# A change to a kernel

A Trainium2 kernel in raw Bass. Each change is traced through the code before it is run; then its result is given, and at the end why.

## The inputs

From the reference program:

~~~python
D_MODEL = 1024
BATCH = 1
SEQ = 512
DEPTH = 2
N_MIX_HEADS = 16
HEAD_DIM = D_MODEL // N_MIX_HEADS
N_HEADS_DIL = 6
DILATED_PAIRS = ((128, 1), (512, 4), (2048, 16))
N_HEADS_DIFF = 4
DIFF_QK_DIM = HEAD_DIM // 2
N_HEADS_SB = 6
D_MIX = (N_HEADS_DIL + N_HEADS_DIFF + N_HEADS_SB) * HEAD_DIM
IN_SIZES = (N_HEADS_DIL * HEAD_DIM,) * 3 + (N_HEADS_DIFF * 2 * DIFF_QK_DIM,) * 2 + (N_HEADS_DIFF * HEAD_DIM,) + (N_HEADS_SB * HEAD_DIM,) * 3
D_IN = sum(IN_SIZES)
D_FF = 2816
Q_BLOCK = 128
NORM_EPS = 1e-6
N_NORMS = 6
D_MIX_2 = D_MODEL
HG_WIDTH = D_MIX_2 // 2
HG_HEAD_DIM = 128
HG_HEADS = HG_WIDTH // HG_HEAD_DIM
HG_CHUNK = 64
NSA_WIDTH = D_MIX_2 - HG_WIDTH
NSA_HEAD_DIM = 64
NSA_HEADS = NSA_WIDTH // NSA_HEAD_DIM
NSA_KV_GROUPS = 2
NSA_HPG = NSA_HEADS // NSA_KV_GROUPS
CMP_BLOCK = 32
CMP_STRIDE = 16
CMP_HIDDEN = 128
SLC_BLOCK = 64
SLC_TOPK = 16
SLC_LOCAL = 2
WINDOW = 512
Q_BLOCK_2 = 64
N_BUCKETS = 32
MAX_DISTANCE = 128
ALPHA = (2.0 * DEPTH) ** 0.25
def setup_inputs(seed=0):
    out = dict(first_inputs(seed))
    for name, value in second_inputs(seed + 1).items():
        if name != "x":
            out[name + "_2"] = value
    return out
def setup_inputs(seed=0):
    import zlib
    import numpy as np
    out = dict(_drawn_inputs(seed))
    spreads = {}
    factors = {'diff_subln_gain': 3.321,
     'hg_lb_param_2': 4.544,
     'hg_norm_w_2': 8.0,
     'cmp_pos_k_2': 64.0,
     'cmp_pos_v_2': 47.011,
     'rel_bias_2': 8.0}
    for name, (base, spread) in spreads.items():
        noise = np.random.default_rng([zlib.crc32(name.encode()), seed]).standard_normal(out[name].shape)
        drawn = base * np.exp(spread * noise) if base else spread * noise
        out[name] = __import__('jax').numpy.asarray(drawn.astype(out[name].dtype))
    for name, factor in factors.items():
        out[name] = (out[name] * factor).astype(out[name].dtype)
    return out
~~~

## The kernel

This version passes the check below. Parts that the changes do not touch are left out, as marked.

~~~python
from contextlib import ExitStack
import math
import numpy as np
import concourse.bass as bass
from concourse import mybir
F32 = mybir.dt.float32
F32R = mybir.dt.float32r
BF16 = mybir.dt.bfloat16
ALU = mybir.AluOpType
ACT = mybir.ActivationFunctionType
AX_X = mybir.AxisListType.X
P = 128
S = 512
NT = S // P
D = 1024
KD = D // P
FF = 2816
KF = FF // P
DEPTH = 2
NSLOT = 2
WIDE = KD * P
# ... lines 22 to 29 left out
DH = 64
# ... lines 31 to 34 left out
NSA = 8
# ... lines 36 to 50 left out
def build(nc, t):
    ctx = ExitStack()
    with ctx:
        bank = [ctx.enter_context(nc.psum_tensor(f"bank{i}", [P, 512], F32)) for i in range(8)]
# ... lines 55 to 59 left out
        xT = at("xT", 0, [P, KD, S])
        yT = at("yT", 4096, [P, KD, S])
        hH = at("hH", 8192, [P, KD, S], F32R)
        hL = at("hL", 12288, [P, KD, S], F32R)
        ring = at("ring", 16384, [P, NSLOT, WIDE])
# ... lines 65 to 68 left out
        mats = at("mats", 26112, [P, 7, P])
        matsb = at("matsb", 27008, [P, 2, P], BF16)
        M = 27136
        guH = at("guH", M, [P, KF, S], F32R)
# ... lines 73 to 80 left out
        MW = ((nc.sbuf_usable_end - base) // 4 - M - S) // 16 * 16
# ... lines 82 to 84 left out
        acc = at("acc", M + MW, [P, S])[:, :]
        mix = at("mix", M, [P, MW])
        projT = mix[:, 0:16 * S].rearrange("p (c s) -> p c s", c=16)
        nsem = {}
        def sem(name):
            nsem[name] = ctx.enter_context(nc.semaphore(name))
            return nsem[name]
        slot_in = [sem(f"slot_in{i}") for i in range(NSLOT)]
        w_hi = sem("w_hi")
        w_lo = sem("w_lo")
        slots_done = sem("slots_done")
# ... lines 96 to 98 left out
        xsq_ready = sem("xsq_ready")
        xsq_summed = sem("xsq_summed")
        acc_steps = sem("acc_steps")
        stat_ready = sem("stat_ready")
        g_scaled = sem("g_scaled")
        h_hi = sem("h_hi")
# ... lines 105 to 107 left out
        g_free = sem("g_free")
        span_in = sem("span_in")
        silu_ready = sem("silu_ready")
        sq_ready = sem("sq_ready")
        sq_used = sem("sq_used")
# ... lines 113 to 115 left out
        x_ready = sem("x_ready")
        h_ready = sem("h_ready")
        par_in = sem("par_in")
# ... lines 119 to 121 left out
        x_in = [sem(f"x_in{i}") for i in range(4)]
        bias_out = ctx.enter_context(nc.semaphore("bias_out"))
# ... lines 124 to 149 left out
        y_done = sem("y_done")
# ... lines 151 to 154 left out
        c_ready = sem("c_ready")
# ... lines 156 to 161 stand in the diff
        c_sum = sem("c_sum")
        e_ready = sem("e_ready")
        e_sq = sem("e_sq")
        v_ready = sem("v_ready")
        var_ready = sem("var_ready")
        sub_ready = sem("sub_ready")
        w_in1 = sem("w_in1")
# ... lines 169 to 203 left out
        sq = sc.take(2 * S).rearrange("p (b s) -> p b s", b=2)
        lnv = sc.take(S)
        rs = sc.take(S)
        tmp = sc.take(2 * S).rearrange("p (b s) -> p b s", b=2)
        gnext = small[:, 344:352]
# ... lines 209 to 211 left out
        onesD, blk64, negL, ident, negones = (mats[:, i, :] for i in (MEAN, HEAD_MEAN, NEG_FROM, IDENT, NEG1))
        def slot_sem(eng, n, i=0, per=0):
            eng.wait_ge(slot_in[n % NSLOT], i * (16 * per // NSLOT) + 16 * (n // NSLOT + 1))
        def landed(eng, n, i=0, per=0):
            eng.wait_ge(w_lo, i * per + (n + 1))
        spares = set()
        ahead = set()
        by_vector = set()
        placed = {}
# ... lines 221 to 225 left out
        def parts_of(n, per=0):
            if per == 0 and n in spares:
                return spareH[:, :], spareL[:, :]
            if per == 0 and n in placed:
                return placed[n][0:2]
            if per == 0 and n in ahead:
                return aheadH[:, :], aheadL[:, :]
            return wH[:, n % NSLOT, :], wL[:, n % NSLOT, :]
        def product(eng, out, n, c0, c1, hi, lo, first, last, per=0):
# ... lines 235 to 238 left out
        def load(eng, n, src, width, i=0, per=0):
# ... lines 240 to 242 left out
        def stream(eng, layer, arr, first, count, n0, width):
            def src(k):
                return arr[bass.ds(layer, 1), bass.ds(k, 1), :, 0:width].rearrange("a b p n -> (a b p) n")
            loops = count // NSLOT
            if loops:
                with eng.Fori(0, loops) as i:
                    for k in range(NSLOT):
                        load(eng, n0 + k, src(i * NSLOT + (first + k)), width, i, NSLOT)
            for k in range(loops * NSLOT, count):
                load(eng, n0 + k, src(first + k), width)
# ... lines 253 to 258 left out
        def hi(eng, n, width=WIDE, i=0, per=0):
            if n >= total_slots[0]:
                return
            slot_sem(eng, n, i, per)
            if per:
                eng.wait_ge(slots_done, i * per + (n - NSLOT + 1))
            elif n in placed:
                eng.wait_ge(slots_done, placed[n][2])
            elif n not in spares and n not in ahead and buffer_before(n) >= 0:
                eng.wait_ge(slots_done, buffer_before(n) + 1)
            eng.activation(parts_of(n, per)[0][:, 0:width], ring[:, n % NSLOT, 0:width], ACT.Copy).then_inc(w_hi, 1)
        def lo(eng, n, width=WIDE, i=0, per=0):
            if n >= total_slots[0] or per == 0 and n in by_vector:
                return
            if per == 0 and n - 1 in by_vector:
                eng.wait_ge(w_lo, n)
            eng.wait_ge(w_hi, i * per + (n + 1))
            h, l = parts_of(n, per)
            eng.tensor_tensor(l[:, 0:width], ring[:, n % NSLOT, 0:width], h[:, 0:width],
                              ALU.subtract).then_inc(w_lo, 1)
        total_slots = [3]
        widths = []
        def width(n):
            return widths[n] if n < len(widths) else WIDE
        def los(eng, a, b):
            for n in range(a, b):
                lo(eng, n, width(n))
        def add_squares(eng, r, m, i=0, per=0):
            eng.wait_ge(sq_ready, i * per + (8 * r + m + 1))
            if m == 0:
                eng.tensor_copy(acc, sq[:, 0, :]).then_inc(sq_used, 1)
                return
            if m == KD - 1:
                eng.wait_ge(stat_ready, 2 * r + 2)
                eng.sem_inc(sq_used, 1)
                return
            eng.wait_ge(sq_used, i * per + (8 * r + m + 2))
            eng.tensor_tensor(acc, acc, sq[:, m % 2, :], ALU.add).then_inc(sq_used, 1)
        def sum_x_squares(eng, p):
            eng.wait_ge(xsq_ready, 8 * p + 8)
            eng.tensor_tensor(yT[:, 0:4, :], yT[:, 0:4, :], yT[:, 4:8, :], ALU.add).then_inc(xsq_part, 1)
            eng.wait_ge(xsq_part, 2 * p + 1)
# ... lines 301 to 312 stand in the diff
                for tile in range(NT):
                    eng.matmul(bank[3][:, tile:tile + 1], acc[:, tile * P:(tile + 1) * P],
                               onesD[:, 0:1], start=True, stop=True, skip_group_check=True)
            eng.matmul(bank[6][:, :], onesD, acc, start=True, stop=True).then_inc(stat_ready, 1)
        def act_root(eng, q, eps, on=6):
            if on == 6:
                eng.wait_ge(stat_ready, q + 1)
            else:
                eng.wait_ge(sq_used, 8 * q + 8 + 2)
# ... lines 322 to 343 stand in the diff
                eng.tensor_tensor(hL[:, m, :], xT[:, m, :], hH[:, m, :], ALU.subtract).then_inc(h_ready, 1)
            else:
                eng.scalar_tensor_tensor(hL[:, m, :], xT[:, m, :], gains[:, m:m + 1], hH[:, m, :],
                                         ALU.mult, ALU.subtract).then_inc(h_ready, 1)
# ... lines 348 to 356 left out
        def vector_lo(eng, n):
            eng.wait_ge(w_hi, n + 1)
            eng.wait_ge(w_lo, n)
# ... lines 360 to 365 stand in the diff
                if m < KD:
                    moved(eng, n, m, b)
                if m + 1 < KD:
# ... lines 369 to 375 stand in the diff
                two = [(bank[b][:, :], *(v[:, kc * P:(kc + 1) * P] for v in parts_of(n + u)))
                       for u, b in enumerate(banks)]
                eng.wait_ge(h_hi, h0 + kc + 1)
                for out, a, b in two:
                    eng.matmul(out, a, hH[:, kc, :], start=(kc == 0), stop=False, skip_group_check=True)
                    eng.matmul(out, b, hH[:, kc, :], start=False, stop=False, skip_group_check=True)
                eng.wait_ge(h_ready, h0 + kc + 1)
                for out, a, b in two:
                    mm = eng.matmul(out, a, hL[:, kc, :], start=False, stop=(kc == KD - 1), skip_group_check=True)
# ... lines 385 to 390 stand in the diff
# ... lines 391 to 449 left out
        def pe_ffn(eng, c, n0, h0, free, stat=None, norm=None, halves=None):
            def slot(i, k, u, per=0, banks=None):
                n = n0 + 2 * k + u
                landed(eng, n, i, 4)
                out = bank[k + 2 * u if banks is None else banks[u]]
                for kc in range(KD):
# ... lines 456 to 466 stand in the diff
                for u in range(2):
                    slot(1, 0, u, 4, THIRD_BANKS)
                eng.wait_ge(g_scaled, KF * c + 2)
# ... lines 470 to 517 left out
        def act_y(eng, r, n1, per_tile, m, i=0, per=0):
# ... lines 519 to 521 left out
        def dve_y(eng, r, m, i=0, per=0):
            add_squares(eng, r, m, i, per)
            dst = yT[:, m, :] if per == 0 else yT[:, bass.ds(i * per + m, 1), :].rearrange("p a s -> p (a s)")
            eng.tensor_copy(dst, bank[4 + m % 2][:, :]).then_inc(y_done, 1)
        def dve_ys(eng, r, halves=False):
            dve_y(eng, r, 0)
            with eng.Fori(0, 3) as i:
# ... lines 529 to 535 stand in the diff
                eng.wait_ge(*((half_sq, 1), (sq_ready, 8 * r + 8))[t])
                eng.tensor_copy(yT[:, KD - 1, at], bank[HALF_BANKS[t]][:, at]).then_inc((half_kept, y_done)[t], 1)
# ... lines 538 to 569 left out
# ... lines 570 to 576 stand in the diff
                    eng.wait_ge(slots_done, i * 4 + (n0 + 2 * k + 1))
                    src = bank[k][:, :]
                else:
# ... lines 580 to 588 stand in the diff
                act_root(eng, stat, EPS_RMS)
# ... lines 590 to 601 left out
            with eng.Fori(1 if stat is None else 2, KF // 2) as i:
                for k in range(2):
                    silu(k, i)
                    hi(eng, n0 + 2 * k + 2, WIDE, i, 4)
# ... lines 606 to 612 stand in the diff
                    lo(eng, n0 + 2 + k, WIDE, i, 4)
# ... lines 614 to 616 left out
        def act_leave_halves(eng, n_last, n, r, q, gains):
            def squares(t):
# ... lines 619 to 626 left out
            def high(t, m):
                at = HALVES[t]
                eng.wait_ge(*((half_x, m + 1), (x_ready, m + 1))[t > 0])
                eng.activation(hH[:, m, at], xT[:, m, at], ACT.Copy,
                               scale=gains[:, m:m + 1]).then_inc((half_hi, h_hi)[t > 0], 1)
# ... lines 632 to 653 left out
        def act_down(eng, n1, take, within=None, halves=False):
# ... lines 655 to 669 left out
        def pool_down(eng, n1):
            with eng.Fori(0, KD // 2 - 1) as i:
                for s in range(6):
# ... lines 673 to 682 stand in the diff
            pool_down(eng, n0 + 2 * KF)
# ... lines 684 to 728 left out
        gcol = small[:, 0:48]
# ... lines 730 to 734 left out
        def pe_proj_T(eng, n0, a, z, banks, h0=None, stat=None):
# ... lines 736 to 779 left out
        def pe_proj_N(eng, n0, banks, w=512, per=(2, 2, 2, 2), taken=None, after={}, between={}):
# ... lines 781 to 800 left out
        def dve_proj_N(eng, n0, banks, dst, w=512, slots=4, scale=None):
# ... lines 802 to 815 left out
        stat = sc.take(64)
# ... lines 817 to 1009 left out
        def z_pair(eng, pair, parts=(0, 1, 3, 2)):
# ... lines 1011 to 1131 left out
        def pe_tile(eng, out, n0, per, m, made, parts_h, parts_l, qs=None):
# ... lines 1133 to 1144 left out
        A1, B1 = 5, 3
        A1_MADE = [(o_taken, 3), None, None, (d_out, 2), (d_out, 4)]
        B1_MADE = [(o_taken, 6), (o_taken, 7), (o_taken, 8)]
        def pe_early1(eng, m, qs=None):
# ... lines 1149 to 1156 left out
        def pe_out1(eng):
            n1 = n_out + A1
            for m, qs in ((0, (0, 1)), (1, (0, 1)), (0, (2,)), (1, (2,))) + tuple((m, None) for m in range(2, KD)):
# ... lines 1160 to 1180 stand in the diff
                landed(eng, n0 + m)
# ... lines 1182 to 1185 left out
                                 parts_h[kc], parts_l[kc], kc == 0, kc == KD - 1)
# ... lines 1187 to 1193 stand in the diff
            cuts = [0] + [names.index([n for n in names if n in found][k]) for k in (3, 6, 9)] + [len(names)]
            def clear(eng, quarter):
                mine = names[cuts[quarter]:cuts[quarter + 1]]
                first = 0
                for k in range(1, len(mine) + 1):
                    if k == len(mine) or nsem[mine[k]].num != nsem[mine[k - 1]].num + 1:
                        eng.sem_clear(range(nsem[mine[first]].num, nsem[mine[k - 1]].num + 1))
                        first = k
                for name in mine:
                    if name in found:
                        eng.sem_inc(nsem[name], found[name])
# ... lines 1205 to 1208 left out
            def _(act):
                clear(act, 1)
            @block.vector
            def _(dve):
                clear(dve, 2)
            @block.gpsimd
# ... lines 1215 to 1238 stand in the diff
            def _(sp):
                for m in range(4):
                    if m < 2:
                        load(sp, m, t["first"][m, :, :], WIDE)
# ... lines 1243 to 1256 stand in the diff
                for n, c in enumerate((0, 320)):
                    pe.matmul(bank[4 + n][0:8, 0:320], rb, onehot[:, c:c + 320], start=True, stop=True).then_inc(c_out, 1)
# ... lines 1259 to 1280 stand in the diff
                dve.tensor_copy(negR[:, 0, :], negL)
# ... lines 1282 to 1288 stand in the diff
        FFN_SLOTS = 2 * KF + 3 * KD
        A, B = 2 * KF, 3 * KD
        n_ffn0, n_in = 0, FFN_SLOTS
# ... lines 1292 to 1305 stand in the diff
            with nc.Block() as block:
                @block.sync
                def _(sp):
                    sp.dma_start(small[:, 0:48], of_layer(layer, "gains1")).then_inc(par_in, 16)
# ... lines 1310 to 1316 stand in the diff
                    sp.dma_start(tab1, t["table1"]).then_inc(tab_in, 16)
# ... lines 1318 to 1325 stand in the diff
                    pe_proj_T(pe, n_in, 0, T_FIRST, T_IN, h0=8, stat=1)
                    pe_proj_N(pe, n_in + T_FIRST, V_BANKS[0], after={2: (ln_ready, 3), 3: (r_steps, 1)})
                    pe.wait_ge(tp_free, T_FIRST)
                    pe_proj_N(pe, n_in + T_FIRST + 4, V_BANKS[1], taken=(0, 1, 2, 3))
# ... lines 1330 to 1339 stand in the diff
                    act.wait_ge(par_in, 64)
# ... lines 1341 to 1351 left out
# ... lines 1352 to 1363 stand in the diff
# ... lines 1364 to 1366 left out
                    dve.tensor_reduce(lamtmp[:, 0:2], lamprod, AX_X, ALU.add).then_inc(seq, 1)
# ... lines 1368 to 1374 stand in the diff
                    vector_lo(dve, n_in)
# ... lines 1376 to 1391 left out
# ... lines 1392 to 1398 stand in the diff
# ... lines 1399 to 1401 left out
                def _(pool):
                    pool_ffn(pool, n_ffn0)
                    los(pool, n_in + 2, n_out + 2)
# ... lines 1405 to 1411 stand in the diff
# ... lines 1412 to 1561 left out
        T2_SLOT = (0, 1, 2, 7, 8, 9, 10, 11, 20, 21, 22, 23, 24, 25, 26, 27)
# ... lines 1563 to 1567 left out
        def act_turn(eng, j):
            eng.wait_ge(slots_done, n_in2 + T2_SLOT[j] + 1)
# ... lines 1570 to 1577 stand in the diff
                landed(eng, n)
            for kc in kcs:
                mm = product(eng, bank[turn_bank(j)][:, :], n, kc * P, (kc + 1) * P,
                             hH[:, kc, :], hL[:, kc, :], kc == 0, kc == KD - 1)
            if KD - 1 in kcs:
                mm.then_inc(slots_done, 1)
# ... lines 1584 to 1672 left out
            def update(u):
                h, b = divmod(u, NT)
                if b == NT - 1:
                    return
                if b == 0 and h >= 2:
                    eng.wait_ge(hrs, 2 * h - 3)
                n = 3 * h + b
                if n:
                    eng.wait_ge(st_ready, n)
                else:
                    eng.wait_ge(vp_free, 10)
                eng.matmul(bank[7][:, 0:P], KDE[:, b, h * P:(h + 1) * P], HV[:, b, h * P:(h + 1) * P],
                           start=True, stop=True).then_inc(u_ready, 1)
# ... lines 1686 to 1949 left out
        def pe_early2(eng, m, qs=None):
# ... lines 1951 to 2116 left out
        def dve_sum(eng, q, n1, per_tile, m, i=0, per=0):
# ... lines 2118 to 2127 left out
        def add_output(eng, m, i=0, per=0):
# ... lines 2129 to 2185 left out
        def pool_low(eng, q, h0):
            for m in range(KD):
# ... lines 2188 to 2200 stand in the diff
            sub(0)
            eng.wait_ge(v_ready, q + 1)
            eng.tensor_tensor(rs, bank[7][:, :], lnv, ALU.subtract).then_inc(var_ready, 1)
            sub(1)
            sub(2)
# ... lines 2206 to 2212 stand in the diff
            if third is not None:
# ... lines 2214 to 2222 left out
        def act_x_scaled(eng):
            eng.activation(yT[:, KD - 1, :], xT[:, KD - 1, :], ACT.Copy, scale=ALPHA).then_inc(x_scaled, 1)
        def act_ln(eng, q, b, third, last=False):
            eng.wait_ge(y_done, 8 * q + 8 + 2)
# ... lines 2227 to 2232 stand in the diff
            eng.wait_ge(ln_ready, q + 1)
            eng.activation(norm_rs, lnv, ACT.Exp, scale=-0.5).then_inc(rs_ready, 1)
            for m in range(KD):
                eng.wait_ge(t_ready, 8 * q + m + 1)
                if not last:
                    eng.activation(hH[:, m, :], yT[:, m, :], ACT.Identity, bias=b[:, m:m + 1]).then_inc(h_hi, 1)
                eng.activation(xT[:, m, :], yT[:, m, :], ACT.Identity, bias=b[:, m:m + 1]).then_inc(x_ready, 1)
        n_in2, n_vg = 0, 16
# ... lines 2241 to 2249 stand in the diff
        ahead.update((1, n_ffn2 + 1, n_next2 + 1))
        widths += [WIDE] * n_vg + [c * VG for c in VG_ROWS]
        for layer in range(DEPTH):
            last = layer == DEPTH - 1
            if last:
                total_slots[0] = n_next2
# ... lines 2256 to 2269 stand in the diff
# ... lines 2270 to 2281 left out
                    if last:
                        for m in range(KD):
                            sp.wait_ge(x_ready, 8 + m + 1)
# ... lines 2285 to 2295 stand in the diff
                    pe_compress_out(pe)
# ... lines 2297 to 2312 left out
                    pe_ffn(pe, 0, n_ffn2, 8, ln_free(1), norm=1)
# ... lines 2314 to 2325 stand in the diff
# ... lines 2326 to 2353 left out
                    for m in range(KD - 1):
# ... lines 2355 to 2357 left out
# ... lines 2358 to 2367 stand in the diff
# ... lines 2368 to 2400 left out
# ... lines 2401 to 2414 stand in the diff
# ... lines 2415 to 2426 left out
    mats = np.zeros((7, P, P), np.float32)
    mats[0] = -1.0
    mats[1] = 1.0 / D
    mats[2] = (j // DH == k // DH) / DH
    mats[3] = -1.0 * (j >= k)
    mats[4] = np.eye(P)
    mats[5] = j > k
    mats[6] = np.where(j >= k, -BIG, 0.0)
# ... lines 2435 to 2458 left out
def laid_out(x, norm_gains, w_ffn_gate, w_ffn_up, w_ffn_down, w_in, w_out, diff_lambda, diff_subln_gain, **second):
# ... lines 2460 to 2482 left out
# ... lines 2483 to 2491 stand in the diff
# ... lines 2492 to 2524 left out
        hq, hf, hi, hg, nq, kc, vc, ks, vs, kw, vw, gt = (w_in_2[l][:, c[i]:c[i + 1]] for i in range(12))
# ... lines 2526 to 2535 left out
        ln.append(np.concatenate([by_partition(v[l]) for v in (ln1_g_2, ln1_b_2, ln2_g_2, ln2_b_2)], 1))
# ... lines 2537 to 2550 left out
    t["spread"] = nc.dram_tensor("spread", (P, NSA, 640), F32).ap()
    t["row"] = nc.dram_tensor("row", (NSA, 640), F32).ap()
# ... lines 2553 to 2557 left out
~~~

## The check

Each version is built for the chip and then run in the instruction-level simulator with its race detector on. The run must end, and the outputs must be finite and agree with the reference within bounds. A version can fail by a data race, a semaphore race, a deadlock, NaN or inf, wrong values, a read of memory that it has not written, or a refusal by the build. The simulator fills memory that was never written with NaN and refuses most reads of bytes that still belong to an earlier tile.

## Change 1, to the kernel above

~~~diff
--- before.py
+++ after.py
@@ -156,6 +156,7 @@
         x_scaled = sem("x_scaled")
         mean_out = sem("mean_out")
         mean_kept = sem("mean_kept")
+        centred = sem("centred")
         early_mid = sem("early_mid")
         shift_ready = sem("shift_ready")
         c_sq = sem("c_sq")
@@ -301,12 +302,14 @@
             eng.tensor_tensor(yT[:, 0:2, :], yT[:, 0:2, :], yT[:, 2:4, :], ALU.add).then_inc(xsq_part, 1)
             eng.wait_ge(xsq_part, 2 * p + 2)
             eng.tensor_tensor(acc, yT[:, 0, :], yT[:, 1, :], ALU.add).then_inc(xsq_summed, 1)
-        def pe_stat_out(eng, r):
+        def pe_stat_out(eng, r, before, after, into):
             eng.wait_ge(sq_used, 8 * r + 7 + 2)
             eng.matmul(bank[6][:, :], onesD, acc, start=True, stop=False, skip_group_check=True)
+            keep_warm(eng, before, into, S // 2)
             eng.wait_ge(sq_ready, 8 * r + 8)
             eng.matmul(bank[6][:, :], onesD, sq[:, 1, :], start=False, stop=True,
                        skip_group_check=True).then_inc(stat_ready, 1)
+            keep_warm(eng, after, into)
         def pe_stat_in(eng, p, columns=False):
             eng.wait_ge(xsq_summed, p + 1)
             if columns:
@@ -322,22 +325,13 @@
             eng.activation(lnv, bank[on][:, :], ACT.Ln, bias=eps).then_inc(ln_ready, 1)
             eng.wait_ge(ln_ready, q + 1)
             eng.activation(rs, lnv, ACT.Exp, scale=-0.5).then_inc(rs_ready, 1)
-        def act_split(eng, xr, gains, squares, third=None, early_slot=None):
+        def act_split(eng, xr, gains, fourth):
             for m in range(KD):
-                if early_slot is not None and m == 2:
-                    hi(eng, early_slot)
-                if third is not None and m == KD - 1:
-                    hi(eng, third)
-                if xr is None:
-                    eng.wait_ge(x_in[m // 2], 16 if m // 2 else 32)
-                else:
-                    eng.wait_ge(x_ready, xr + m + 1)
-                if gains is None:
-                    eng.activation(hH[:, m, :], xT[:, m, :], ACT.Copy).then_inc(h_hi, 1)
-                else:
-                    eng.activation(hH[:, m, :], xT[:, m, :], ACT.Copy, scale=gains[:, m:m + 1]).then_inc(h_hi, 1)
-                if squares:
-                    eng.activation(yT[:, m, :], xT[:, m, :], ACT.Square).then_inc(xsq_ready, 1)
+                if m == 4:
+                    hi(eng, fourth)
+                eng.wait_ge(x_ready, xr + m + 1)
+                eng.activation(hH[:, m, :], xT[:, m, :], ACT.Copy, scale=gains[:, m:m + 1]).then_inc(h_hi, 1)
+                eng.activation(yT[:, m, :], xT[:, m, :], ACT.Square).then_inc(xsq_ready, 1)
         def rest(eng, h0, m, gains):
             eng.wait_ge(h_hi, h0 + m + 1)
             if gains is None:
@@ -360,6 +354,7 @@
             h, l = parts_of(n)
             eng.tensor_tensor(l, ring[:, n % NSLOT, :], h, ALU.subtract).then_inc(w_lo, 1)
         def dve_post(eng, q, n, g, third, h0=None, gains=None, b=None):
+            vector_lo(eng, third)
             eng.wait_ge(rs_ready, q + 1)
             scaled(eng, n, 0, g)
             for m in range(KD + 1):
@@ -369,7 +364,7 @@
                     scaled(eng, n, m + 1, g)
                 if m >= 1 and h0 is not None:
                     rest(eng, h0, m - 1, gains)
-            vector_lo(eng, third)
+            vector_lo(eng, third + 1)
         def pair_of(eng, n, h0, banks=(0, 2)):
             landed(eng, n + 1)
             for kc in range(KD):
@@ -385,6 +380,25 @@
                     if kc == KD - 1:
                         mm.then_inc(slots_done, 1)
         THIRD_BANKS = (4, 5)
+        JOINT_BANKS = (0, 2, 1)
+        def joint_of(eng, n, h0, banks):
+            landed(eng, n + len(banks) - 1)
+            for kc in range(KD):
+                eng.wait_ge(h_hi, h0 + kc + 1)
+                for u, b in enumerate(banks):
+                    high, low = (v[:, kc * P:(kc + 1) * P] for v in parts_of(n + u))
+                    eng.matmul(bank[b][:, :], high, hH[:, kc, :], start=(kc == 0), stop=False, skip_group_check=True)
+                    eng.matmul(bank[b][:, :], low, hH[:, kc, :], start=False, stop=False, skip_group_check=True)
+                eng.wait_ge(h_ready, h0 + kc + 1)
+                for u, b in enumerate(banks):
+                    mm = eng.matmul(bank[b][:, :], parts_of(n + u)[0][:, kc * P:(kc + 1) * P], hL[:, kc, :],
+                                    start=False, stop=(kc == KD - 1), skip_group_check=True)
+                    if kc == KD - 1:
+                        mm.then_inc(slots_done, 1)
+        def keep_warm(eng, times, into, columns=S):
+            for _ in range(times):
+                eng.matmul(bank[into][:, 0:columns], ident, mats[:, 0:columns // P, :], start=True, stop=True,
+                           skip_group_check=True)
         HALVES = (slice(0, S // 2), slice(S // 2, S), slice(0, S))
         SPLIT = 3
         HALF_BANKS = (5, 3)
@@ -456,11 +470,12 @@
                     mm = product(eng, out[:, :], n, kc * P, (kc + 1) * P,
                                  hH[:, kc, :], hL[:, kc, :], kc == 0, kc == KD - 1, per)
                 mm.then_inc(slots_done, 1)
-            if n0:
-                eng.wait_ge(g_free, KF * c + 1)
+            eng.wait_ge(g_free, KF * c + 2)
+            if norm is not None:
                 pair_of(eng, n0, h0)
-            eng.wait_ge(g_free, KF * c + 2)
-            slot(0, 1, 0)
+                slot(0, 1, 0)
+            elif n0:
+                joint_of(eng, n0, h0, JOINT_BANKS)
             slot(0, 1, 1)
             if stat is not None:
                 pe_stat_in(eng, stat)
@@ -529,7 +544,10 @@
                 for m in (1, 2):
                     dve_y(eng, r, m, i, 2)
             if not halves:
-                dve_y(eng, r, KD - 1)
+                eng.wait_ge(sq_ready, 8 * r + 8)
+                eng.tensor_copy(yT[:, KD - 1, :], bank[5][:, :]).then_inc(y_done, 1)
+                eng.wait_ge(stat_ready, 2 * r + 2)
+                eng.sem_inc(sq_used, 1)
         def dve_leave_halves(eng, n, r, q, g, h0, gains):
             def kept(t):
                 at = HALVES[t]
@@ -570,7 +588,7 @@
             eng.sem_inc(sq_used, 1)
             chunks(1, 0, SPLIT)
             chunks(2, SPLIT, KD)
-        def act_silu(eng, c, n0, stat=None, third=False):
+        def act_silu(eng, c, n0, stat=None):
             def silu(k, i=0):
                 if stat is None:
                     eng.wait_ge(g_free, i * 2 + (KF * c + k + 1))
@@ -580,9 +598,8 @@
                     eng.wait_ge(g_scaled, i * 2 + (KF * c + k + 1))
                     src = tmp[:, k, :]
                 eng.activation(tmp[:, k, :], src, ACT.Silu).then_inc(silu_ready, 1)
-            if n0 and not third:
-                hi(eng, n0 + 2)
-            hi(eng, n0 + 3)
+            if stat is None:
+                hi(eng, n0 + 3)
             hi(eng, n0 + 4)
             if stat is not None:
                 hi(eng, n0 + 5)
@@ -606,7 +623,7 @@
                     hi(eng, n0 + 2 * k + 3, WIDE, i, 4)
             eng.preload_act_table_set(EXP_LN)
         def pool_silu(eng, n0):
-            for k in range(0 if n0 else 1, 4):
+            for k in range(0 if n0 else 2, 4):
                 lo(eng, n0 + 2 + k)
             with eng.Fori(1, KF // 2) as i:
                 for k in range(4):
@@ -673,10 +690,11 @@
                     lo(eng, n1 + s + 2, WIDE, i, 6)
             for s in range(6):
                 lo(eng, n1 + 3 * (KD - 2) + s + 2, WIDE)
-        def act_ffn(eng, c, r, n0, q, third=False, halves=False):
-            act_silu(eng, c, n0, q, third)
+        def act_ffn(eng, c, r, n0, q, halves=False):
+            act_silu(eng, c, n0, q)
             act_down(eng, n0 + 2 * KF, lambda m, i, per: act_y(eng, r, n0 + 2 * KF, 3, m, i, per), halves=halves)
             if not halves:
+                hi(eng, n0 + FFN_SLOTS + 2)
                 act_root(eng, q + 1, EPS_RMS)
         def pool_ffn(eng, n0):
             pool_silu(eng, n0)
@@ -1160,21 +1178,31 @@
                 if qs is None:
                     eng.wait_ge(y_done, 8 + m + 1)
                 pe_tile(eng, bank[4 + m % 2][:, :], n1, B1, m, B1_MADE, OUT_H[A1:], OUT_L[A1:], qs)
+        OUT_SQ = (3, 7)
         def act_out1(eng):
             for m in range(KD):
                 eng.wait_ge(y_done, 8 + m + 3)
                 eng.wait_ge(sq_used, 8 + m + 1)
-                eng.activation(sq[:, m % 2, :], yT[:, m, :], ACT.Square).then_inc(sq_ready, 1)
-                if m in (1, 4, 6):
-                    hi(eng, n_out + A1 + 2 + (1, 4, 6).index(m))
+                to = bank[OUT_SQ[m % 2]][:, :] if m < KD - 1 else sq[:, 1, :]
+                eng.activation(to, yT[:, m, :], ACT.Square).then_inc(sq_ready, 1)
+                if m in (1, 3, 5, 7):
+                    hi(eng, n_out + A1 + 2 + (1, 3, 5, 7).index(m))
         def dve_out1(eng):
+            def add(m):
+                eng.wait_ge(sq_ready, 8 + m + 1)
+                if m == 0:
+                    eng.tensor_copy(acc, bank[OUT_SQ[0]][:, :]).then_inc(sq_used, 1)
+                    return
+                eng.wait_ge(sq_used, 8 + m + 2)
+                eng.tensor_tensor(acc, bank[OUT_SQ[m % 2]][:, :], acc, ALU.add).then_inc(sq_used, 1)
             eng.wait_ge(early_out, KD)
             for m in range(KD):
+                if m:
+                    add(m - 1)
                 eng.wait_ge(*tile_end(n_out + A1, B1, m, KD - 1))
                 eng.tensor_tensor(yT[:, m, :], bank[4 + m % 2][:, :], early[:, m, :], ALU.add).then_inc(y_done, 1)
-                if m:
-                    add_squares(eng, 1, m - 1)
-            add_squares(eng, 1, KD - 1)
+            eng.wait_ge(stat_ready, 4)
+            eng.sem_inc(sq_used, 1)
         def pe_out(eng, n0, free, made, parts_h, parts_l):
             def col(m):
                 free(eng, m)
@@ -1187,7 +1215,7 @@
                 mm.then_inc(slots_done, 1)
             for m in range(KD):
                 col(m)
-        found = {"slot_in0": 32, "slot_in1": 32, "w_hi": 3, "w_lo": 3, "slots_done": 2, "h_hi": KD, "h_ready": KD,
+        found = {"slot_in0": 48, "slot_in1": 32, "w_hi": 4, "w_lo": 4, "slots_done": 3, "h_hi": KD, "h_ready": KD,
                  "xsq_ready": KD, "g_free": 2, "sq_used": 2, "y_done": 2}
         def start_layer(block):
             names = sorted(nsem, key=lambda name: nsem[name].num)
@@ -1215,24 +1243,39 @@
             def _(pool):
                 clear(pool, 3)
         onehot, rb, rows8 = mix[0:33, 0:640], mix[0:33, 640:648], mix[0:8, 648:1288]
-        spread = mix[:, 14336:14336 + NSA * 640].rearrange("p (h x) -> p h x", h=NSA)
         def bias_table(first, count, step):
             return bass.AP(tensor=t["spread"].tensor, offset=first * 640 + P - 1,
                            ap=[[NSA * 640 - 1, P], [step * 640, count], [1, S]])
         spares.add(2)
         ahead.add(1)
-        by_vector.add(0)
+        by_vector.update((0, 1))
         def pe_first(eng):
-            for n, b in enumerate((0, 2)):
+            def high(n, kc, v, first=False):
+                return eng.matmul(bank[JOINT_BANKS[n]][:, :], parts_of(n)[0][:, kc * P:(kc + 1) * P], v[:, kc, :],
+                                  start=first, stop=False, skip_group_check=True)
+            def low(n, kc):
+                return eng.matmul(bank[JOINT_BANKS[n]][:, :], parts_of(n)[1][:, kc * P:(kc + 1) * P], hH[:, kc, :],
+                                  start=False, stop=(kc == KD - 1), skip_group_check=True)
+            eng.wait_ge(w_hi, 1)
+            for kc in range(KD + 1):
+                if kc < KD:
+                    eng.wait_ge(h_hi, kc + 1)
+                    high(0, kc, hH, kc == 0)
+                if kc:
+                    if kc == 1:
+                        landed(eng, 0)
+                    eng.wait_ge(h_ready, kc)
+                    high(0, kc - 1, hL)
+                    mm = low(0, kc - 1)
+            mm.then_inc(slots_done, 1)
+            for n in (1, 2):
+                eng.wait_ge(w_hi, n + 1)
+                for kc in range(KD):
+                    high(n, kc, hH, kc == 0)
+                    high(n, kc, hL)
                 landed(eng, n)
                 for kc in range(KD):
-                    a, c = (v[:, kc * P:(kc + 1) * P] for v in parts_of(n))
-                    eng.wait_ge(h_hi, kc + 1)
-                    eng.matmul(bank[b][:, :], a, hH[:, kc, :], start=(kc == 0), stop=False, skip_group_check=True)
-                    eng.matmul(bank[b][:, :], c, hH[:, kc, :], start=False, stop=False, skip_group_check=True)
-                    eng.wait_ge(h_ready, kc + 1)
-                    mm = eng.matmul(bank[b][:, :], a, hL[:, kc, :], start=False, stop=(kc == KD - 1),
-                                    skip_group_check=True)
+                    mm = low(n, kc)
                 mm.then_inc(slots_done, 1)
         with nc.Block() as block:
             @block.sync
@@ -1243,14 +1286,12 @@
                     sp.dma_start(xT[:, 2 * m:2 * m + 2, :], t["xT"][:, 2 * m:2 * m + 2, :]).then_inc(x_in[m], 16)
                 sp.wait_ge(c_done, 2)
                 sp.dma_start(t["row"], rows8).then_inc(w_in1, 16)
-                for n in range(2, 4):
+                sp.dma_start(mats[:, :, :], t["mats"]).then_inc(par_in, 16)
+                for n in range(2, 5):
                     load(sp, n, t["first"][n, :, :], WIDE)
-                sp.dma_start(mats[:, :, :], t["mats"]).then_inc(par_in, 16)
                 sp.wait_ge(w_in1, 16)
-                sp.dma_start(spread, t["row"].unsqueeze(0).broadcast_to([P, NSA, 640])).then_inc(w_in1, 16)
-                sp.wait_ge(w_in1, 32)
-                sp.dma_start(t["spread"], spread).then_inc(bias_out, 16)
-                slot_sem(sp, 3)
+                sp.dma_start(t["spread"], t["row"].unsqueeze(0).broadcast_to([P, NSA, 640])).then_inc(bias_out, 16)
+                slot_sem(sp, 4)
             @block.tensor
             def _(pe):
                 pe.wait_ge(tab_in, 48)
@@ -1259,22 +1300,31 @@
                 pe_first(pe)
             @block.scalar
             def _(act):
-                act.dma_start(gnext, t["gfirst"]).then_inc(x_in[0], 16)
                 act.dma_start(onehot, t["onehot"]).then_inc(tab_in, 16)
                 act.dma_start(rb[0:32, :], t["rel_bias"]).then_inc(tab_in, 16)
                 act.dma_start(rb[32:33, :], t["one8"]).then_inc(tab_in, 16)
+                act.dma_start(gnext, t["gfirst"]).then_inc(x_in[0], 16)
                 act.preload_act_table_set(EXP_LN)
                 hi(act, 0)
-                act_split(act, None, gnext, True, early_slot=1)
+                for m in range(KD):
+                    if m == 2:
+                        hi(act, 1)
+                    act.wait_ge(x_in[m // 2], 16 if m // 2 else 32)
+                    act.activation(hH[:, m, :], xT[:, m, :], ACT.Copy, scale=gnext[:, m:m + 1]).then_inc(h_hi, 1)
                 hi(act, 2)
+                for m in range(KD):
+                    act.activation(yT[:, m, :], xT[:, m, :], ACT.Square).then_inc(xsq_ready, 1)
+                hi(act, 3)
             @block.vector
             def _(dve):
                 for n, c in enumerate((0, 320)):
                     dve.wait_ge(c_out, n + 1)
                     dve.tensor_copy(rows8[:, c:c + 320], bank[4 + n][0:8, 0:320]).then_inc(c_done, 1)
-                vector_lo(dve, 0)
+                dve.wait_ge(w_hi, 1)
+                dve.tensor_tensor(parts_of(0)[1], ring[:, 0, :], parts_of(0)[0], ALU.subtract).then_inc(w_lo, 1)
                 for m in range(KD):
                     rest(dve, 0, m, gnext)
+                vector_lo(dve, 1)
                 dve.wait_ge(par_in, 16)
                 dve.tensor_copy(matsb[:, 0, :], ident)
                 dve.tensor_copy(matsb[:, 1, :], mats[:, MASK, :])
@@ -1282,7 +1332,7 @@
                 dve.tensor_copy(negR[:, 1, :], negones)
             @block.gpsimd
             def _(pool):
-                los(pool, 1, 3)
+                los(pool, 2, 4)
         by_vector.clear()
         with nc.Block() as block:
             start_layer(block)
@@ -1292,14 +1342,17 @@
         n_out = n_in + N_IN
         n_ffn1 = n_out + KD
         n_next = n_ffn1 + FFN_SLOTS
-        total_slots[0] = n_next + 3
-        spares.update((2, n_ffn1 + 2, n_next + 2))
-        by_vector.update((3, n_in - 1, n_in, n_in + 1, n_in + 2, n_in + 3, n_ffn1 + 2, n_ffn1 + 3, n_next + 2))
+        total_slots[0] = n_next + 4
+        spares.update((2, n_ffn1 + 2))
+        by_vector.update((n_in - 1, n_in, n_in + 1, n_in + 2, n_in + 3, n_ffn1 + 2, n_ffn1 + 3, n_next + 2, n_next + 3))
         ahead.update((1, n_in, n_ffn1 + 1, n_next + 1))
         def place(v, k):
             return v[:, k:k + 2, :].rearrange("p c s -> p (c s)")
         placed.update({n_in + 1: (place(guL, 4), place(guL, 6), n_in - 2),
-                       n_in + 2: (place(guH, 5), place(guH, 7), n_in - 1)})
+                       n_in + 2: (place(guH, 5), place(guH, 7), n_in - 1),
+                       n_ffn1: (place(guH, 16), place(guH, 18), n_out + A1),
+                       n_next: (place(guH, 0), place(guH, 2), n_next - 2),
+                       n_next + 2: (place(guH, 4), place(guH, 6), n_next - 2)})
         def of_layer(layer, name):
             return t[name][bass.ds(layer, 1), :, :].rearrange("a p n -> (a p) n")
         for layer in range(DEPTH):
@@ -1310,7 +1363,7 @@
                     sp.dma_start(small[:, 98:100], of_layer(layer, "subg")).then_inc(par_in, 16)
                     sp.dma_start(lam_in[:, 0:129], of_layer(layer, "lam")).then_inc(par_in, 16)
                     sp.dma_start(gnext, of_layer(layer, "gnext")).then_inc(par_in, 16)
-                    stream(sp, layer, t["w8_1"], 4, A - 4, n_ffn0 + 4, WIDE)
+                    stream(sp, layer, t["w8_1"], 5, A - 5, n_ffn0 + 5, WIDE)
                     stream_down(sp, layer, t["down_1"], 0, n_ffn0 + A)
                     stream(sp, layer, t["w8_1"], A, 4, n_in, WIDE)
                     sp.wait_ge(slots_done, n_in)
@@ -1318,8 +1371,8 @@
                     stream(sp, layer, t["w8_1"], A + 4, N_IN + KD - 4, n_in + 4, WIDE)
                     stream(sp, layer, t["w8_1"], A + N_IN + KD, A, n_ffn1, WIDE)
                     stream_down(sp, layer, t["down_1"], B, n_ffn1 + A)
-                    stream(sp, layer, t["next_1"], 0, 4, n_next, WIDE)
-                    slot_sem(sp, n_next + 3)
+                    stream(sp, layer, t["next_1"], 0, 5, n_next, WIDE)
+                    slot_sem(sp, n_next + 4)
                 @block.tensor
                 def _(pe):
                     pe_ffn(pe, 0, n_ffn0, 0, rms_free(0), stat=0, halves=0)
@@ -1330,10 +1383,10 @@
                     pe_soft(pe)
                     pe_stick(pe)
                     pe_out1(pe)
-                    pe_stat_out(pe, 1)
+                    pe_stat_out(pe, 1, 1, 4, 7)
                     pe_ffn(pe, 1, n_ffn1, 16, rms_free(2), stat=2)
-                    pe_stat_out(pe, 2)
-                    pair_of(pe, n_next, 24)
+                    pe_stat_out(pe, 2, 0, 4, 3)
+                    joint_of(pe, n_next, 24, JOINT_BANKS if layer < DEPTH - 1 else (0, 2, 7))
                 @block.scalar
                 def _(act):
                     act_ffn(act, 0, 0, n_ffn0, 0, halves=True)
@@ -1352,12 +1405,11 @@
                     act_stick(act)
                     act_out1(act)
                     act_root(act, 3, EPS_RMS)
-                    act_split(act, 8, gcol[:, 32:40], True, n_ffn1 + 2)
-                    act_ffn(act, 1, 2, n_ffn1, 4, third=True)
-                    act_split(act, 16, gnext, True, n_next + 2)
+                    act_split(act, 8, gcol[:, 32:40], n_ffn1 + 3)
+                    act_ffn(act, 1, 2, n_ffn1, 4)
+                    act_split(act, 16, gnext, n_next + 3)
                 @block.vector
                 def _(dve):
-                    vector_lo(dve, 3)
                     sum_x_squares(dve, 0)
                     dve.wait_ge(par_in, 64)
                     dve.tensor_scalar(ghalf, gcol, 0.5, None, ALU.mult).then_inc(seq, 1)
@@ -1368,7 +1420,6 @@
                     dve.tensor_scalar(subg, subg, small[:, 99:100], None, ALU.mult).then_inc(seq, 1)
                     dve.wait_ge(seq, 4)
                     dve.wait_ge(rs_ready, 1)
-                    dve.wait_ge(bias_out, 16)
                     dve_ffn(dve, 0, n_ffn0, True)
                     dve_ys(dve, 0, halves=True)
                     vector_lo(dve, n_in - 1)
@@ -1392,7 +1443,6 @@
                     dve_stick(dve)
                     dve_out1(dve)
                     dve_post(dve, 3, 8, gcol[:, 24:32], n_ffn1 + 2, 16, gcol[:, 32:40])
-                    vector_lo(dve, n_ffn1 + 3)
                     sum_x_squares(dve, 2)
                     dve.wait_ge(rs_ready, 5)
                     dve_ffn(dve, 1, n_ffn1, True)
@@ -1405,7 +1455,6 @@
                     pool_diff(pool)
                     los(pool, n_out + 2, n_ffn1 + 2)
                     pool_ffn(pool, n_ffn1)
-                    lo(pool, n_next + 2)
             with nc.Block() as block:
                 start_layer(block)
         HQ, HGT, NQ, KCM, VCM, KSL, KWI = 0, 4, 8, 12, 13, 14, 15
@@ -1570,8 +1619,8 @@
             p = T2_ORDER[j]
             eng.activation(projT[:, p, :], bank[turn_bank(j)][:, :], ACT.Copy,
                            scale=-DH ** -0.5 if NQ <= p < NQ + 4 else 1.0).then_inc(tp_free, 1)
-        def pe_turn(eng, j, kcs=range(KD)):
-            n = n_in2 + T2_SLOT[j]
+        def pe_turn(eng, j, kcs=range(KD), slot=None):
+            n = n_in2 + T2_SLOT[j] if slot is None else slot
             if 0 in kcs:
                 if j > 2:
                     eng.wait_ge(tp_free, j if j >= T2_EARLY else j - 1)
@@ -2188,13 +2237,22 @@
                 eng.wait_ge(h_hi, h0 + m + 1)
                 eng.wait_ge(x_ready, 8 * q + m + 1)
                 eng.tensor_tensor(hL[:, m, :], xT[:, m, :], hH[:, m, :], ALU.subtract).then_inc(h_ready, 1)
+        mean = sq[:, 1, :]
+        SUB_BY_POOL = range(4, KD)
+        def pool_centre(eng):
+            eng.wait_ge(mean_kept, 2)
+            for m in SUB_BY_POOL:
+                eng.tensor_tensor(yT[:, m, :], yT[:, m, :], mean, ALU.subtract).then_inc(centred, 1)
         def dve_ln(eng, q, g, third):
             def sub(m):
                 if m == KD - 1:
                     eng.wait_ge(y_done, 8 * q + 8 + 2)
                 eng.tensor_tensor(yT[:, m, :], yT[:, m, :], bank[6][:, :], ALU.subtract).then_inc(sub_ready, 1)
             def scale(m):
-                eng.wait_ge(sub_ready, 8 * q + m + 1)
+                if third is None and m in SUB_BY_POOL:
+                    eng.wait_ge(centred, m - SUB_BY_POOL[0] + 1)
+                else:
+                    eng.wait_ge(sub_ready, 8 * q + m + 1)
                 eng.scalar_tensor_tensor(yT[:, m, :], yT[:, m, :], g[:, m:m + 1], norm_rs,
                                          ALU.mult, ALU.mult).then_inc(t_ready, 1)
             eng.wait_ge(e_sq, q + 1)
@@ -2206,7 +2264,7 @@
             eng.wait_ge(rs_ready, q + 1)
             scale(0)
             for m in range(KD):
-                if m + 3 < KD:
+                if m + 3 < (KD if third is not None else SUB_BY_POOL[0]):
                     sub(m + 3)
                 if m + 1 < KD:
                     scale(m + 1)
@@ -2227,6 +2285,8 @@
             eng.activation(sq[:, 0, :], yT[:, KD - 1, :], ACT.Square).then_inc(c_sq, 1)
             eng.wait_ge(e_ready, q + 1)
             eng.activation(lnv, bank[6][:, :], ACT.Square).then_inc(e_sq, 1)
+            if last:
+                eng.activation(mean, bank[6][:, :], ACT.Copy).then_inc(mean_kept, 1)
             hi(eng, third)
             eng.wait_ge(var_ready, q + 1)
             eng.activation(lnv, rs, ACT.Ln, bias=EPS_LN).then_inc(ln_ready, 1)
@@ -2241,9 +2301,10 @@
         n_out2 = 28
         n_ffn2 = n_out2 + KD
         n_next2 = n_ffn2 + FFN_SLOTS
-        total_slots[0] = n_next2 + 3
+        total_slots[0] = n_next2 + 4
         spares.clear()
         spares.update((2, n_ffn2 + 2, n_next2 + 2))
+        placed.clear()
         by_vector.clear()
         by_vector.update((n_ffn2 + 2, n_next2 + 2))
         ahead.clear()
@@ -2256,14 +2317,13 @@
             with nc.Block() as block:
                 @block.sync
                 def _(sp):
-                    stream(sp, layer, t["w8_2"], 4, 1, n_in2 + 4, WIDE)
+                    stream(sp, layer, t["w8_2"], 5, 1, n_in2 + 5, WIDE)
                     sp.dma_start(par, of_layer(layer, "par2")).then_inc(par_in, 16)
                     sp.dma_start(small[:, 0:32], of_layer(layer, "ln2")).then_inc(par_in, 16)
                     sp.dma_start(flags, of_layer(layer, "flags")).then_inc(par_in, 16)
                     sp.dma_start(T2[:, 2:4, :], of_layer(layer, "lbp")).then_inc(par_in, 16)
                     sp.dma_start(valid, t["valid"]).then_inc(par_in, 16)
                     sp.dma_start(w1k, of_layer(layer, "w1k")).then_inc(w_in1, 16)
-                    stream(sp, layer, t["w8_2"], 5, 1, n_in2 + 5, WIDE)
                     sp.dma_start(w1v, of_layer(layer, "w1v")).then_inc(w_in1, 16)
                     stream(sp, layer, t["w8_2"], 6, 2, n_in2 + 6, WIDE)
                     sp.dma_start(mix[:, span_at:span_at + 2048], t["table2"]).then_inc(span_in, 16)
@@ -2285,11 +2345,10 @@
                             sp.dma_start(t["out"][:, m:m + 1, :], xT[:, m:m + 1, :]).then_inc(io, 16)
                         sp.wait_ge(io, 16 * KD)
                     else:
-                        stream(sp, layer, t["next_2"], 0, 4, n_next2, WIDE)
-                        slot_sem(sp, n_next2 + 3)
+                        stream(sp, layer, t["next_2"], 0, 5, n_next2, WIDE)
+                        slot_sem(sp, n_next2 + 4)
                 @block.tensor
                 def _(pe):
-                    pe_turn(pe, 2)
                     pe_proj_N(pe, n_in2 + 3, (1, 3, 4, 5))
                     pe_compress(pe)
                     pe_turn(pe, 3)
@@ -2314,12 +2373,12 @@
                     pe_layer_norm(pe, 1)
                     if not last:
                         pair_of(pe, n_next2, 16)
+                        pe_turn(pe, 2, slot=n_next2 + 2)
                 @block.scalar
                 def _(act):
+                    hi(act, n_in2 + 4)
                     for j in range(3):
                         act_turn(act, j)
-                        if j:
-                            hi(act, n_in2 + j + 2)
                     act.preload_act_table_set(EXP_LN)
                     hi(act, n_in2 + 5)
                     for n in range(3):
@@ -2358,10 +2417,11 @@
                         if m == KD - 3:
                             hi(act, n_ffn2 + 1)
                     act_ln(act, 0, b1, n_ffn2 + 2)
-                    act_silu(act, 0, n_ffn2, third=True)
+                    act_silu(act, 0, n_ffn2)
                     act_x_scaled(act)
                     act_down(act, n_ffn2 + A, lambda m, i, per: None, act_squares)
                     act_ln(act, 1, b2, n_next2 + 2, last)
+                    hi(act, n_next2 + 3)
                 @block.vector
                 def _(dve):
                     dve.wait_ge(par_in, 80)
@@ -2401,14 +2461,16 @@
                     dve_ln(dve, 1, g2, None if last else n_next2 + 2)
                 @block.gpsimd
                 def _(pool):
-                    los(pool, 3, n_in2 + 22)
+                    los(pool, 4, n_in2 + 22)
                     pool_hgrn(pool)
                     los(pool, n_out2 + 2, n_ffn2 + 2)
                     pool_low(pool, 0, 8)
                     pool_ffn(pool, n_ffn2)
-                    if not last:
+                    if last:
+                        pool_centre(pool)
+                    else:
                         pool_low(pool, 1, 16)
-                        lo(pool, n_next2 + 2)
+                        lo(pool, n_next2 + 3)
             if not last:
                 with nc.Block() as block:
                     start_layer(block)
@@ -2483,9 +2545,9 @@
     keep = np.broadcast_to(np.array([1.0 - i for i in init], np.float32).reshape(DEPTH, 1, 1), (DEPTH, P, 1))
     a["subg"] = np.concatenate([gain, keep], 2)
     laid_out_2(a, **second)
-    a["first"] = a["w8_1"][0, 0:4]
-    a["next_1"] = np.stack([a["w8_1"][l, 0:4] for l in range(1, DEPTH)] + [a["w8_2"][0, 0:4]])
-    a["next_2"] = np.stack([a["w8_2"][l, 0:4] for l in range(1, DEPTH)] + [a["w8_2"][0, 0:4]])
+    a["first"] = a["w8_1"][0, 0:5]
+    a["next_1"] = np.stack([a["w8_1"][l, 0:5] for l in range(1, DEPTH)] + [a["w8_2"][0, 0:5]])
+    a["next_2"] = np.stack([a["w8_2"][l, 0:5] for l in range(1, DEPTH)] + [a["w8_2"][0, 0:5]])
     return {k: np.ascontiguousarray(v) for k, v in a.items()}
 def bucket(n):
     exact = 16
~~~

### Trace

1. Hunks in order, without judgement.
 - `centred` semaphore added.
 - `pe_stat_out` gains `keep_warm` matmuls into bank 7 or 3.
 - `act_split` reduced; `dve_post` runs `vector_lo` for third and third+1.
 - `joint_of` multiplies three slots into the banks it is given; `pe_ffn` uses it with `JOINT_BANKS` (0,2,1).
 - `dve_ys` copies bank 5 before its `stat_ready` wait.
 - `act_silu`, `pool_silu`, `act_ffn`: which `hi`/`lo` runs where.
 - `act_out1`/`dve_out1`: squares go through banks 3 and 7.
 - `found` counts; `spread` becomes a DRAM-to-DRAM DMA; `pe_first` split.
 - `placed` gains `n_ffn1`, `n_next`, `n_next+2`; streams start at 5; `dve.wait_ge(bias_out, 16)` removed.
 - Second half: `pe_turn` gets `slot`; `pool_centre` and `mean = sq[:, 1, :]` added; `act_ln` copies bank 6 to `mean` when `last`.
 - Host arrays grow from 4 to 5 slots.

2. Initial counts. Loads 0..4 put slots 0,2,4 on `slot_in0` (48) and 1,3 on `slot_in1` (32). `hi` 0..3 gives `w_hi` 4. DVE splits 0 and 1, and `los(pool, 2, 4)` splits 2 and 3, so `w_lo` is 4. `pe_first` increments `slots_done` three times. All equal `found`.

3. Order of the first block. PE waits `w_hi` 1, then `h_hi` kc+1, then `landed(0)`. DVE does slot 0's low part, eight `rest`, then `vector_lo(dve, 1)`. Pool's `lo(2)` waits `w_lo` 2 because 1 is in `by_vector`. ACT's `hi(3)` needs load 3 in ring slot 1, which slot 1's split on DVE frees. No cycle appears in the printed lines. `gnext` arrives under `x_in[0]` 32, awaited by ACT before its use, and DVE follows `h_hi`.

4. FFN start. With `n0` = 0, slot 3 is already split; ACT does `hi(4)`, `hi(5)` and Pool `range(2, 4)` does `lo(4)`, `lo(5)`. With `n_ffn1` = n_out+8, `act_out1` does `hi` of n_out+7..n_out+10, which is `n_ffn1-1`..`n_ffn1+2`; `act_split` adds `n_ffn1+3`, `act_silu` +4 and +5. Each slot occurs once. `vector_lo(third)` at the head of `dve_post` needs Pool's lows through `n_ffn1+1`, which do not depend on `dve_post`. Closed.

5. Squares in PSUM. Before r=1, `sq_used` = 2+8 = 10. ACT at m waits 9+m: m=0 and 1 go; m=2 needs 11, after `add(0)` has read bank 3; m=7 needs 16, after `add(5)`. `add(m)` waits 10+m, so the writes of `acc` are ordered. `pe_stat_out(1)` waits 17, all seven adds, before `keep_warm` overwrites bank 7. Each DVE add has one PSUM input, as the Trainium skill's PSUM page allows. `dve_out1` ends at 18. Closed by `eng.wait_ge(sq_used, 8 * r + 7 + 2)`.

6. The r=2 tail. PE waits 25 = 18+7. DVE copies bank 5 after `sq_ready` 24, that is after ACT's square, then waits `stat_ready` 6. PE does not need that final `sq_used`, so there is no cycle.

7. `placed` for `n_next` and `n_next+2` takes guH chunks 0..3 and 4..7 and waits `slots_done` n_next-2, i.e. through slot n_next-3, the first of the last tile's three down slots, which holds chunks 0..7. Free by then. `n_ffn1` takes chunks 16..19 of the mixer area after n_out+5; that area's tenants are in lines left out.

8. `bias_out`. Does the removed wait leave a reader behind? The SBUF `spread` is gone, so the guL overlap goes with it. Readers of `t["spread"]` through `bias_table` are left out; whether they wait is not shown.

9. Second half slots. `pe_turn(pe, 2, slot=n_next2 + 2)` makes the third `slots_done`; ACT's `hi(n_next2 + 3)` and Pool's low give four. In the next layer ACT starts at `hi(n_in2 + 4)` and Pool at 4. When `last`, `total_slots` = `n_next2` turns the extra calls into returns. Counts agree.

10. `pool_centre` waits `mean_kept` 2, while the printed code increments it once. The semaphore existed before and its other uses are left out, so the 2 is undecided. Pool reads only SBUF, legal for GpSimd. `centred` counts 1..4 for m=4..7, and `scale(m)` waits m-3. Pool subtracts 4..7 and DVE 0..3, so no chunk is done twice.

11. Who reads bank 6 around the new copy, in the last layer at q=1? ACT's queue:
 `eng.activation(lnv, bank[6][:, :], ACT.Square).then_inc(e_sq, 1)`
 `eng.activation(mean, bank[6][:, :], ACT.Copy).then_inc(mean_kept, 1)`
 DVE's queue: `eng.wait_ge(e_sq, q + 1)`, then `sub(0)`, whose second input is `bank[6][:, :]`.
 The first ACT read meets `e_sq` before DVE starts. The second comes after the increment, and `dve_ln` has no wait on `mean_kept`. So when `e_sq` reaches 2, DVE's `sub(0)` and ACT's Copy are both released onto the same bank and all four quadrants.

12. Could something else order them? `sub(0)` waits nothing beyond `e_sq`. `v_ready`, before the `rs` subtraction, stands after `sub(0)`, and ACT's Copy has no wait on `sub_ready`. With `third` None the DVE subtracts 0..3 all read bank 6; `sub(3)` follows `rs_ready` and so follows the Copy on ACT's queue, but `sub(0)` has no such order. Is read against read harmless? The Trainium skill's PSUM page says ScalarE and VectorE reads of one bank and quadrant collide, reads against reads included, with `PSUM_COLLISION` and wrong data. The old position of the `e_sq` wait, before `sub(0)`, which does not use `lnv`, separated exactly such a pair. The suspicion stands.

13. Ranking. Step 11's bank conflict follows from printed lines, and both accesses are released by the same event. The open points of steps 7, 8 and 10 rest on left-out lines and are weaker; two of them would also be races. Slot counts and deadlock checks closed. The forecast is a data race: ACT's copy of the mean and DVE's first centring meet on PSUM bank 6 in the last layer norm.

Verdict before the run: it fails with a data race (chance of passing: 10 in 100).

### Result

The version read memory that it had not written, or went out of bounds.

~~~text
RuntimeError: Attempt to read data for sbuf tensor wH_54 (id: 11) accessed memory that's uninitialized
~~~

## Trying a fix

The message names wH, whose bytes are read before any write. Slot 3 is in neither spares, ahead nor placed, so `parts_of(3)` gives `wH[:, 1, :]`. The first block now calls `hi(act, 3)` and `los(pool, 2, 4)`, but both helpers return when `n >= total_slots[0]`, still 3 from `total_slots = [3]`. Slot 3 is never split, and `w_hi` and `w_lo` end at 3, not the 4 of step 2. `start_layer` nevertheless credits 4, so `landed` passes and `slot(0, 1, 1)` multiplies unwritten weights. The change removed the later split: `hi(eng, n0 + 3)` under a stat, and `vector_lo(dve, 3)`. The repair can let the first block split four slots. Raising the limit does that and matches `n_next + 4` and `n_next2 + 4`, the other printed limits, already raised.

~~~diff
--- before.py
+++ after.py
@@ -278,5 +278,5 @@
             eng.tensor_tensor(l[:, 0:width], ring[:, n % NSLOT, 0:width], h[:, 0:width],
                               ALU.subtract).then_inc(w_lo, 1)
-        total_slots = [3]
+        total_slots = [4]
         widths = []
         def width(n):
~~~

With the limit at 4, ACT and Pool write both parts of slot 3, and `w_hi` and `w_lo` really reach the credited 4. Load 3 follows slot 1's split on DVE, and load 4 follows slot 2's on Pool, so no cycle appears. The remaining risk lies in what the early stop hid: the new `placed` areas, `mean_kept` at 2, the readers of `t["spread"]`, and the two bank 6 reads. These rest largely on left-out lines, and weigh less than the clear fit of this cause. Chance of passing: 86 in 100.

The patched version failed with a data race.

~~~text
PsumBankConflict: PSUM bank conflict (core 0): DVE READ(bank6) and the earlier Activation READ(bank6) both use PSUM bank 6, partitions 0-31, and nothing orders them: the earlier instruction is Activation instruction #1797 and engine DVE is only synchronized with Activation instructions through #1796. Two engines may not access one 2048-byte PSUM bank within the same 32-partition quadrant at the same time, reads included and whether or not their bytes overlap (here partitions 0-127 on Activation and 0-127 on DVE): the bank is one single-ported RAM per partition and the hardware does not arbitrate. On trn2 the NEFF runs to completion and NRT reports TRAINIUM_NC_ERROR_TYPE_PSUM_COLLISION (NRT_EXEC_COMPLETED_WITH_ERR, code 1004), a colliding read can return corrupted data and a colliding Activation or DVE write is mostly dropped; measured for every pairing of a PE write, an Activation read or write and a DVE read or write in one block, clean across quadrants and across banks. Order the two with a semaphore wait, or put them on different banks. (neuron-cc's scheduler fences such pairs, in
~~~

### A second try, on top of the first

The first fault is gone: the run passes the read of wH, and another fault that it hid now shows, the one of step 11. The message sets a DVE read of bank 6 against Activation #1797 and says DVE is synchronized through #1796. That fits `act_ln` with `last`: #1796 is likely the Square that increments `e_sq`, #1797 the Copy into `mean` after it. DVE's `sub(0)` waits only for `e_sq`. The added Copy line set it off. A repair can finish both ACT reads before `sub(0)`. Putting the Copy before the Square does so, since ACT is in order and `e_sq` then follows both. A DVE wait on `mean_kept` would also serve, but would rest on its count, whose other uses are left out.

~~~diff
--- before.py
+++ after.py
@@ -2285,7 +2285,7 @@
             eng.activation(sq[:, 0, :], yT[:, KD - 1, :], ACT.Square).then_inc(c_sq, 1)
             eng.wait_ge(e_ready, q + 1)
-            eng.activation(lnv, bank[6][:, :], ACT.Square).then_inc(e_sq, 1)
             if last:
                 eng.activation(mean, bank[6][:, :], ACT.Copy).then_inc(mean_kept, 1)
+            eng.activation(lnv, bank[6][:, :], ACT.Square).then_inc(e_sq, 1)
             hi(eng, third)
             eng.wait_ge(var_ready, q + 1)
~~~

`e_sq` now certifies both ACT reads of bank 6, so every later DVE read there is ordered. The two instructions stay adjacent behind the same `e_ready` wait, so no count changes, no cycle arises, and the overwrite of `sq[:, 1, :]` has the same guards as before. Pool may start beside the Square, but touches only `yT` and `mean`. What remains is a fault still hidden behind this one, such as the wait of `pool_centre` for 2, and that risk is moderate. Chance of passing: 87 in 100.

The patched version passed the check.

The pass confirms the two mends together: slot 3 is split, and both ACT reads of bank 6 precede `sub(0)`. It does not prove any other hunk alone, and the patched version was not run on a chip. The first try's order of loads 3 and 4 behind the splits rests on the body of `load`, which is left out. The first try also called `n_next + 4` and `n_next2 + 4` the other printed limits; `total_slots[0] = n_next2` for the last layer is printed too, and it is rightly not raised, since nothing follows that layer. The patch cures both faults and undoes nothing. Its one cost is order: the Square that raises `e_sq` now stands behind the Copy, so `sub(0)` cannot overlap that Copy, which the shared bank forbids anyway.

## Why change 1 failed

The first rule is in the code: `hi` and `lo` emit nothing when `n >= total_slots[0]`, and the limit that counts is the one in force while the block is built. `total_slots[0] = n_next + 4` runs only after the first block. Before the change, `found` said 3 and the later calls split slot 3. A chip would be harmed too: PE would multiply by whatever bytes lay in `wH` and `wL`.

The second is the rule of the Trainium skill's PSUM page that step 12 cites. Before the change `act_ln` read bank 6 once at this place, and `e_sq` was raised by that read.

The trace in hindsight. Step 2 went wrong: "`hi` 0..3 gives `w_hi` 4" and "`los(pool, 2, 4)` splits 2 and 3" count calls, not emitted instructions, so its "All equal `found`" is false. The early return and `total_slots = [3]` are both printed. Step 3 then treated `hi(3)` as existing, and step 4 built on "slot 3 is already split". Step 9 applied the same guard to the last layer, so it was known but not tried on the first block.

Steps 11 and 12 hold: the second run stopped on bank 6 once the first fault was gone. In the patched version ACT's Copy stands before the Square that raises `e_sq`. Step 13 ranked that fault first although slot 3 is met far earlier, so its forecast named a real race but not the failure that came. Its "Slot counts and deadlock checks closed" is false for the slot counts.

To carry over. When a change extends a preloaded sequence and raises preset semaphore counts to match, evaluate every helper's early return with the limit in force where the call is built, and check that each raised count has an emitted instruction or transfer behind it.
